# Transformer block: feed-forward, windowed and memory attention, convolution, top-k sparse attention

A Trainium2 kernel in Tile, and a series of changes to it. Each change is traced through the code, then its result is given.

The kernel keeps 512 tokens of width 1024 as eight `x` tiles and runs projections on TensorE, most of them as three matmuls over operands split into a high and a low part. Each `Attend` unit computes scores into PSUM, takes a softmax into tiles of tag `raw` with ScalarE's `Exp` and VectorE's `reciprocal`, then transposes the weights and multiplies them with the values. `pipeline` runs `scores` two units ahead of `apply`, while convolution taps are issued beside it. Temporaries share the `NBUF` slots of tag `b`, large activations use tag `y`, and weights stream through `raw`, `whi` and `wlo`. Dependencies between engines are tracked per tile access in program order, and the waits are generated from them.

## The inputs

The reference program's inputs, by name, type and shape:

~~~text
x: float32 [1, 512, 1024]
mem: float32 [1, 256, 1024]
positions: int32 [1, 512]
g_ffn1: float32 [1, 1024]
w_ffn1_gate: float32 [1, 1024, 2816]
w_ffn1_up: float32 [1, 1024, 2816]
w_ffn1_down: float32 [1, 2816, 1024]
g_mix: float32 [1, 1024]
w_in: float32 [1, 1024, 1536]
g_q: float32 [1, 64]
g_k: float32 [1, 64]
sinks: float32 [1, 8]
w_dw: float32 [1, 31, 256]
b_dw: float32 [1, 256]
g_conv_ln: float32 [1, 256]
b_conv_ln: float32 [1, 256]
g_mem: float32 [1, 1024]
w_mem_kv: float32 [1, 1024, 512]
g_mq: float32 [1, 64]
g_mk: float32 [1, 64]
w_out: float32 [1, 1024, 1024]
g_ffn2: float32 [1, 1024]
w_ffn2_gate: float32 [1, 1024, 2816]
w_ffn2_up: float32 [1, 1024, 2816]
w_ffn2_down: float32 [1, 2816, 1024]
c_2: float32 [1, 1024]
positions_2: int32 [1, 512]
ada_w_2: float32 [2, 1024, 6144]
ada_b_2: float32 [2, 6144]
norm1_g_2: float32 [2, 1024]
norm2_g_2: float32 [2, 1024]
attn_w_in_2: float32 [1, 1024, 2120]
attn_q_norm_g_2: float32 [1, 64]
attn_k_norm_g_2: float32 [1, 64]
idx_k_ln_g_2: float32 [1, 64]
idx_k_ln_b_2: float32 [1, 64]
attn_w_out_2: float32 [1, 1024, 1024]
conv_w_in_2: float32 [1, 1024, 3072]
conv_w_2: float32 [1, 3, 1024]
conv_w_out_2: float32 [1, 1024, 1024]
ffn_w_gate_2: float32 [2, 1024, 2816]
ffn_w_up_2: float32 [2, 1024, 2816]
ffn_w_down_2: float32 [2, 2816, 1024]
~~~

## The kernel

This version passes the check below. Parts that the changes do not touch are left out, as marked.

~~~python
from contextlib import ExitStack
import concourse.bass as bass
import concourse.tile as tile
from concourse import mybir
F32 = mybir.dt.float32
F32R = mybir.dt.float32r
I32 = mybir.dt.int32
AF = mybir.ActivationFunctionType
OP = mybir.AluOpType
AX = mybir.AxisListType
P = 128
T = 512
NB = 4
D = 1024
KD = 8
DFF = 2816
KF = 22
MEM = 256
HD = 64
GROUPS = ((0, 8), (8, 8), (16, 6))
EPS = 1e-6
NEG = -1e30
TAKEN = -3e38
TOPK = 128
NBUF = 21
NRAW = 6
NW = 5
HT = T // 2
HALVES = (slice(0, HT), slice(HT, T))
INV_FREQ_1 = [1.0, 0.1939227432012558, 0.03760603070259094, 0.007292664609849453, 0.0014142135623842478,
              0.00027424818836152554, 5.3182957344688475e-05, 1.0313385246263351e-05]
INV_FREQ_2 = [1.0, 0.7498942017555237, 0.5623413324356079, 0.4216965138912201, 0.3162277638912201,
              0.23713737726211548, 0.17782793939113617, 0.1333521455526352, 0.10000000149011612,
              0.0749894231557846, 0.05623413249850273, 0.04216964915394783, 0.03162277489900589,
              0.023713737726211548, 0.017782794311642647, 0.013335213996469975, 0.009999999776482582,
              0.007498942315578461, 0.005623413249850273, 0.0042169648222625256, 0.003162277629598975,
              0.0023713738191872835, 0.0017782794311642647, 0.0013335214462131262, 0.0010000000474974513,
              0.0007498941849917173, 0.000562341301701963, 0.0004216965171508491, 0.0003162277571391314,
              0.00023713737027719617, 0.00017782794020604342, 0.0001333521504420787]
NF1, NF2 = 8, 32
NF = NF1 + NF2
MAGIC = 12582912.0
INV_2PI = 0.15915494309189535
PI2_A = 6.28125
PI2_B = 0.0019350051879882812
PI2_C = 3.0199159819e-07
HALF_PI = 1.5707963267948966
PI_IN = 3.1415925
VEC = {}
# ... lines 50 to 57 left out
NVEC = _n
NCONST = 128 + 256 + NF
def body(tc, io, out, upto=None):
    nc = tc.nc
    ctx = ExitStack()
    with ctx:
        def pool(name, **kw):
            return ctx.enter_context(tc.tile_pool(name=name, **kw))
        one = pool("one", bufs=1)
        wp = pool("wp", bufs=1)
        yp = pool("yp", bufs=8)
        bp = pool("bp", bufs=NBUF)
        sp = pool("sp", bufs=1)
        pp = pool("pp", bufs=1, space=bass.MemoryType.PSUM)
        def btile(shape=(P, T), dt=F32, name="b"):
            return bp.tile(list(shape), dt, tag="b", name=name, bufs=NBUF)
        def ytile(shape=(P, NB, T), dt=F32R, name="y"):
            return yp.tile(list(shape), dt, tag="y", name=name, bufs=8)
        def small(w, name, bufs=4, dt=F32):
            return sp.tile([P, w], dt, tag=name, name=name, bufs=bufs)
        def acc(shape=(P, T), name="acc"):
            return pp.tile(list(shape), F32, tag="acc", name=name, bufs=4)
        def aux(shape=(P, T), name="aux"):
            return pp.tile(list(shape), F32, tag="aux", name=name, bufs=4)
        act = nc.scalar.activation
        tt = nc.vector.tensor_tensor
        ts = nc.vector.tensor_scalar
        stt = nc.vector.scalar_tensor_tensor
        mm = nc.tensor.matmul
        const = one.tile([P, NCONST], F32, name="const")
        vec = one.tile([P, NVEC], F32, name="vec")
        posi = one.tile([P, 2 * NB], I32, name="posi")
        nc.sync.dma_start(out=vec, in_=io["vec"])
        x = [one.tile([P, T], F32, name=f"x{k}") for k in range(KD)]
# ... lines 92 to 95 left out
        ones = one.tile([P, 1], F32, name="ones")
        nc.vector.memset(ones, 1.0)
        mhalf = one.tile([P, 64], F32, name="mhalf")
        nc.gpsimd.memset(mhalf, -0.5)
        def V(name, i=None, n=1):
            a, b = VEC[name]
            return vec[:, a:b] if i is None else vec[:, a + i:a + i + n]
        def split_hi(hi, src, scale=None, bias=None):
            if bias is not None:
                act(hi, src, AF.Identity, bias=bias)
            elif scale is not None:
                act(hi, src, AF.Copy, scale=scale)
            else:
                act(hi, src, AF.Copy)
        def split_lo(lo, src, hi, scale=None, bias=None):
            h = hi.bitcast(F32)
            if bias is not None:
                stt(out=lo, in0=src, scalar=bias, in1=h, op0=OP.add, op1=OP.subtract)
            elif scale is not None:
                stt(out=lo, in0=src, scalar=scale, in1=h, op0=OP.mult, op1=OP.subtract)
            else:
                tt(lo, src, h, op=OP.subtract)
        def split(hi, lo, src, **kw):
            split_hi(hi, src, **kw)
            split_lo(lo, src, hi, **kw)
        def weights(ap, n=1024, pool_lo=False):
            raw = wp.tile([P, 1024], F32, tag="raw", name="raw", bufs=NRAW)
            hi = wp.tile([P, 1024], F32R, tag="whi", name="whi", bufs=NW)
            lo = wp.tile([P, 1024], F32R, tag="wlo", name="wlo", bufs=NW)
            nc.sync.dma_start(out=raw[:, 0:n], in_=ap)
            split_hi(hi[:, 0:n], raw[:, 0:n])
            if pool_lo:
                nc.gpsimd.tensor_tensor(lo[:, 0:n], raw[:, 0:n], hi[:, 0:n].bitcast(F32), op=OP.subtract)
            else:
                split_lo(lo[:, 0:n], raw[:, 0:n], hi[:, 0:n])
            return hi, lo
        def mm3(o, ah, al, bh, bl, first, last):
            mm(o, ah, bh, start=first, stop=False)
            mm(o, ah, bl, start=False, stop=False)
            mm(o, al, bh, start=False, stop=last)
        def rsqrt(dst, var, n):
            nc.gpsimd.tensor_tensor(dst, var, mhalf[:, 0:n], op=OP.pow)
        def bc(ap, shape, axis):
            return ap.unsqueeze(axis).to_broadcast(list(shape))
        class Pair:
            def __init__(self, hi, lo):
                self.hi, self.lo = hi, lo
        class Chunks:
            def __init__(self, n=KD, name="h"):
                self.t = [(ytile(name=name + "hi"), ytile(name=name + "lo")) for _ in range(n // NB)]
            def hi(self, k):
                return self.t[k // NB][0][:, k % NB, :]
            def lo(self, k):
                return self.t[k // NB][1][:, k % NB, :]
        def feat_part(o, w, h, n, c, order=None):
            hi, lo = w
            order = order or range(n)
            for i, k in enumerate(order):
                r = slice(k * P, (k + 1) * P)
                mm3(o[:, c], hi[:, r], lo[:, r], h.hi(k)[:, c], h.lo(k)[:, c], i == 0, i == n - 1)
        def feat(ap, h, n=KD, halves=False, w=None, order=None):
            w = w or weights(ap, n * P)
            o = acc()
            for c in HALVES if halves else (slice(0, T),):
                feat_part(o, w, h, n, c, order)
            return o
        def toks(aps, h, cols, nb=NB, halves=False, pool_lo=False):
            o = [acc() for _ in range(nb)]
            aps = [aps[i] for i in range(4)]
            ws = [None] * 4
            for bs in (range(0, 2), range(2, 4)) if halves else (range(nb),):
                for i, ap in enumerate(aps):
                    if ws[i] is None:
                        ws[i] = weights(ap, pool_lo=pool_lo)
                    hi, lo = ws[i]
                    for j in range(2):
                        k = 2 * i + j
                        c = slice(j * cols, (j + 1) * cols)
                        for b in bs:
                            r = slice(b * P, (b + 1) * P)
                            mm(o[b][:, 0:cols], h.hi(k)[:, r], hi[:, c], start=(k == 0), stop=False)
                            mm(o[b][:, 0:cols], h.lo(k)[:, r], hi[:, c], start=False, stop=False)
                            mm(o[b][:, 0:cols], h.hi(k)[:, r], lo[:, c], start=False, stop=(k == KD - 1))
            return o
        class Norm:
            def __init__(self, g, shift=None, src=None, nt=T):
                self.g, self.shift, self.nt = g, shift, nt
                self.src = src or x
                self.ss = self.h = self.R = None
            def alloc(self):
                if self.h is None:
                    self.h = Chunks()
            def squares(self, m, c):
                if self.ss is None:
                    self.ss = btile(name="ss")
                    self.r = small(NB, "rstd")
                if m == 0:
                    act(self.ss[:, c], self.src[m][:, c], AF.Square)
                else:
                    sq = btile(name="sq")
                    act(sq[:, c], self.src[m][:, c], AF.Square)
                    tt(self.ss[:, c], self.ss[:, c], sq[:, c], op=OP.add)
            def chunk(self, m, c):
                if self.shift is None:
                    self.alloc()
                    split(self.h.hi(m)[:, c], self.h.lo(m)[:, c], self.src[m][:, c], scale=self.g[:, m:m + 1])
                else:
                    self.squares(m, c)
            def rstd(self, c):
                b0, b1 = c.start // P, c.stop // P
                s = aux([P, NB], name="ssum")
                for b in range(b0, b1):
                    mm(s[:, b:b + 1], self.ss[:, b * P:(b + 1) * P], ones, start=(b == b0), stop=(b == b1 - 1))
                v = small(NB, "var")
                ts(v[:, b0:b1], s[:, b0:b1], 1.0 / D, EPS, op0=OP.mult, op1=OP.add)
                rsqrt(self.r[:, b0:b1], v[:, b0:b1], b1 - b0)
            def wide(self, c):
                rb = aux(name="rb")
                for b in range(c.start // P, c.stop // P):
                    nc.tensor.transpose(rb[:, b * P:(b + 1) * P], self.r[:, b:b + 1].to_broadcast([P, P]), ident)
                return rb
            def late(self, wide=True):
                c = slice(0, self.nt)
                for m in range(KD):
                    self.squares(m, c)
                self.rstd(c)
                if wide:
                    self.R = btile(name="R")
                    act(self.R, self.wide(c), AF.Copy)
            def finish(self, c):
                if self.shift is None:
                    return
                self.rstd(c)
                rb = self.wide(c)
                self.alloc()
                for m in range(KD):
                    t = btile(name="nt")
                    stt(out=t[:, c], in0=self.src[m][:, c], scalar=self.g[:, m:m + 1], in1=rb[:, c], op0=OP.mult, op1=OP.mult)
                    split(self.h.hi(m)[:, c], self.h.lo(m)[:, c], t[:, c], bias=self.shift[:, m:m + 1])
        cact = one.tile([P, KD], F32, name="cact")
        mod = [one.tile([P, 48], F32, name=f"mod{i}") for i in range(2)]
        gm = [[one.tile([P, KD], F32, name=f"gm{i}{j}") for j in range(2)] for i in range(2)]
        def ada_steps():
            for i in range(2):
                for s in range(6):
                    a = [btile(name="ada") for _ in range(2)]
                    for k in range(KD):
                        raw = wp.tile([P, 1024], F32, tag="raw", name="raw", bufs=NRAW)
# ... lines 244 to 262 left out
        def ada_go(n):
            for _ in range(n):
                if next(ada, "end") == "end":
                    return
        def mod_part(i, s):
            return mod[i][:, s * KD:(s + 1) * KD]
        def project(wpieces, n, src, coef, nxt, order=None):
            s = [coef if isinstance(coef, float) else coef[:, m:m + 1] for m in range(KD)]
            def update(m, o, c):
                stt(out=x[m][:, c], in0=o[:, c], scalar=s[m], in1=x[m][:, c], op0=OP.mult, op1=OP.add)
                if nxt is not None:
                    nxt.chunk(m, c)
# ... lines 275 to 285 left out
        def ffn(norm, wg, wu, wd, coef, nxt, ada_n=0, ada_from=0, w0=None, side={}):
            h = norm.h
            for gi, (k0, n) in enumerate(GROUPS):
                hid = Chunks(name="hid")
                for m in range(k0, k0 + n):
# ... lines 291 to 294 left out
                    R = norm.R
# ... lines 296 to 327 left out
        def out_proj(w, y, coef, nxt, order=None):
            project([w[m] for m in range(KD)], KD, y, coef, nxt, order)
        cosb = one.tile([P, NB, NF], F32, name="cosb")
        sinb = one.tile([P, NB, NF], F32, name="sinb")
        t1q = [one.tile([P, NB, NF1], F32, name=f"t1q{i}") for i in range(4)]
        t1k = [one.tile([P, NB, NF1], F32, name=f"t1k{i}") for i in range(4)]
        tabs = {n: (one.tile([P, NB, HD], F32, name=f"C{n}"), one.tile([P, NB, HD], F32, name=f"S{n}")) for n in "qki"}
        def tables():
# ... lines 336 to 341 left out
            tt(ang[:, :, NF1:NF], bc(posf[:, NB:2 * NB], [P, NB, NF2], 2), bc(invf[:, NF1:NF], [P, NB, NF2], 1), op=OP.mult)
            for dst, turn in ((sinb, 0.0), (cosb, 0.25)):
                k = btile(name="turns")[:, 0:w].rearrange("p (b f) -> p b f", b=NB)
                r = btile(name="red")[:, 0:w].rearrange("p (b f) -> p b f", b=NB)
                ts(k, ang, INV_2PI, turn, op0=OP.mult, op1=OP.add)
                ts(k, k, MAGIC, None, op0=OP.add)
                ts(k, k, MAGIC, None, op0=OP.subtract)
                stt(out=r, in0=k, scalar=-PI2_A, in1=ang, op0=OP.mult, op1=OP.add)
                stt(out=r, in0=k, scalar=-PI2_B, in1=r, op0=OP.mult, op1=OP.add)
                stt(out=r, in0=k, scalar=-PI2_C, in1=r, op0=OP.mult, op1=OP.add)
                if turn:
                    ts(r, r, HALF_PI, None, op0=OP.add)
                ts(r, r, PI_IN, -PI_IN, op0=OP.min, op1=OP.max)
                act(dst, r, AF.Sin)
            s1 = [P, NB, NF1]
            for tab, g in ((t1q, "gq"), (t1k, "gk")):
# ... lines 358 to 364 left out
            for n, g in (("q", "gq2"), ("k", "gk2")):
# ... lines 366 to 368 left out
                tt(ct[:, :, 32:64], c2, gb, op=OP.mult)
                ts(st[:, :, 32:64], s2v, -1.0, None, op0=OP.mult)
                tt(st[:, :, 0:32], st[:, :, 32:64], gb, op=OP.mult)
                tt(st[:, :, 32:64], s2v, ga, op=OP.mult)
            ct, st = tabs["i"]
            nc.vector.tensor_copy(ct[:, :, 0:32], c2)
            nc.vector.tensor_copy(ct[:, :, 32:64], c2)
            ts(st[:, :, 0:32], s2v, -1.0, None, op0=OP.mult)
            nc.vector.tensor_copy(st[:, :, 32:64], s2v)
        def rope16(q, nh, tab):
            sh = [P, NB, nh, NF1]
            v = q.rearrange("p b (h d) -> p b h d", d=HD)
            a, c = v[:, :, :, 0:8], v[:, :, :, 8:16]
            n = NB * nh * NF1
            t = [btile(name="rp")[:, 0:n].rearrange("p (b h f) -> p b h f", b=NB, h=nh) for i in range(4)]
            w = [bc(tab[i], sh, 2) for i in range(4)]
            nc.gpsimd.tensor_tensor(t[0], a, w[0], op=OP.mult)
            nc.gpsimd.tensor_tensor(t[1], c, w[1], op=OP.mult)
            tt(t[2], c, w[2], op=OP.mult)
            tt(t[3], a, w[3], op=OP.mult)
            tt(a, t[0], t[1], op=OP.subtract)
            tt(c, t[2], t[3], op=OP.add)
        def rope64(dst, q, nh, tab, b, mult=None):
            ct, st = tab
            v = q.rearrange("p (h d) -> p h d", d=HD)
            o = dst.rearrange("p (h d) -> p h d", d=HD)
            t = btile(name="rt")[:, 0:nh * HD].rearrange("p (h d) -> p h d", d=HD)
            sh = [P, nh, 32]
            nc.gpsimd.tensor_tensor(t[:, :, 0:32], v[:, :, 32:64], bc(st[:, b, 0:32], sh, 1), op=OP.mult)
            nc.gpsimd.tensor_tensor(t[:, :, 32:64], v[:, :, 0:32], bc(st[:, b, 32:64], sh, 1), op=OP.mult)
            (mult or nc.vector).tensor_tensor(o, v, bc(ct[:, b, :], [P, nh, HD], 1), op=OP.mult)
            tt(o, o, t, op=OP.add)
        def head_squares(v, src, nh, scale=None):
            sq = btile(name="hsq")[:, 0:nh * HD]
            if scale is None:
                act(sq, src, AF.Square)
            else:
                act(sq, src, AF.Square, scale=scale)
            nc.vector.tensor_reduce(v, sq.rearrange("p (h d) -> p h d", d=HD), axis=AX.X, op=OP.add)
        def head_rstd(r, v):
            ts(v, v, 1.0 / HD, EPS, op0=OP.mult, op1=OP.add)
            act(r, v, AF.Sqrt)
            nc.vector.reciprocal(r, r)
            tt(v, v, r, op=OP.mult)
            tt(v, v, r, op=OP.mult)
            ts(v, v, -0.5, 1.5, op0=OP.mult, op1=OP.add)
            tt(r, r, v, op=OP.mult)
        def scale_heads(dst, src, r, nh):
            tt(dst.rearrange("p (h d) -> p h d", d=HD), src.rearrange("p (h d) -> p h d", d=HD),
               bc(r, [P, nh, HD], 2), op=OP.mult)
        def transposes(src, n, name="tp"):
            o = aux([P, NB, P], name=name)
            for i in range(n):
                nc.tensor.transpose(o[:, i, :], src[i], ident)
            return o
        def twice(dst, src, n, r=None):
            o = dst.rearrange("p (h t d) -> p h t d", t=2, d=HD)
            v = src.rearrange("p (h d) -> p h d", d=HD).unsqueeze(2).to_broadcast([P, n, 2, HD])
            if r is None:
                nc.vector.tensor_copy(o, v)
            else:
                tt(o, v, r.unsqueeze(2).unsqueeze(3).to_broadcast([P, n, 2, HD]), op=OP.mult)
        def split_twice(hi, lo, src, n, **kw):
            sh = [P, n, 2, HD]
            v = src.rearrange("p (h d) -> p h d", d=HD).unsqueeze(2).to_broadcast(sh)
            hv = hi.rearrange("p (h t d) -> p h t d", t=2, d=HD)
            lv = lo.rearrange("p (h t d) -> p h t d", t=2, d=HD)
            split_hi(hv, v, **kw)
            for i in range(n):
                split_lo(lv[:, i], v[:, i], hv[:, i], **kw)
        class Attend:
            def __init__(self, heads, qt, kget, nk, mask, sc, negsink, vget, dst, whole=False):
                self.whole = whole
                self.a = heads, qt, kget, nk, mask, sc, negsink, vget, dst
            def scores(self):
                heads, qt, kget, nk, mask, sc, negsink, vget, dst = self.a
                per = 4 if nk <= 2 * P else 2
                sb = [wp.tile([P, 1024], F32, tag="raw", name="S", bufs=NRAW) for _ in range(4 // per)]
                self.S = S = [sb[i // per][:, (i % per) * nk:(i % per + 1) * nk] for i in range(4)]
                self.src = list(S)
                hp = 2 if nk <= 2 * P else 1
                sets = [[0, 2], [1, 3]] if hp == 2 else [[i] for i in range(4)]
                mx = small(4, "mx", 6)
                for g0 in range(0, len(sets), 2):
                    two = sets[g0:g0 + 2]
                    os = [acc([P, T], name="S") for _ in two]
                    for e in range(hp):
                        c = slice(e * nk, (e + 1) * nk)
                        for step in range(3):
                            for g, o in zip(two, os):
                                qh, ql = qt(heads[g[e]])
                                kh, kl = kget(heads[g[e]])
                                mm(o[:, c], (qh, qh, ql)[step], (kh, kl, kh)[step], start=(e == 0 and step == 0),
                                   stop=(e == hp - 1 and step == 2), skip_group_check=True)
                        for g, o in zip(two, os):
                            i = g[e]
                            if mask is not None:
                                nc.vector.tensor_tensor_reduce(out=S[i], in0=o[:, c], in1=mask, scale=1.0, scalar=TAKEN,
                                                               op0=OP.add, op1=OP.max, accum_out=mx[:, i:i + 1])
                            else:
                                nc.vector.tensor_reduce(mx[:, i:i + 1], o[:, c], axis=AX.X, op=OP.max)
                                self.src[i] = o[:, c]
                self.negm = negm = small(4, "negm", 6)
                stt(out=negm, in0=mx, scalar=-1.0, in1=sc, op0=OP.mult, op1=OP.mult)
                if negsink is not None:
                    tt(negm, negm, negsink, op=OP.min)
            def weigh(self):
                heads, qt, kget, nk, mask, sc, negsink, vget, dst = self.a
                S, negm = self.S, self.negm
                den = small(4, "den", 6)
                for i in range(4):
                    act(S[i], self.src[i], AF.Exp, scale=sc[:, i:i + 1], bias=negm[:, i:i + 1], accum_out=den[:, i:i + 1])
                if negsink is not None:
                    e = small(4, "es", 6)
                    tt(e, negm, negsink, op=OP.subtract)
                    act(e, e, AF.Exp)
                    tt(den, den, e, op=OP.add)
                rec = small(4, "rec", 6)
                nc.vector.reciprocal(rec, den)
                for i in range(4):
                    ts(S[i], S[i], rec[:, i:i + 1], None, op0=OP.mult)
            def apply(self):
                heads, qt, kget, nk, mask, sc, negsink, vget, dst = self.a
                S = self.S
                nkb = nk // P
                y = aux(name="y")
                for j0 in range(0, nkb, 2):
                    if self.whole:
                        w = wp.tile([P, 2, T], F32, tag="wlo", name="pt", bufs=NW)
                    else:
                        hi = wp.tile([P, 2, T], F32R, tag="whi", name="pthi", bufs=NW)
                        lo = wp.tile([P, 2, T], F32R, tag="wlo", name="ptlo", bufs=NW)
                    for j in range(j0, min(j0 + 2, nkb)):
                        pt = transposes([S[i][:, j * P:(j + 1) * P] for i in range(4)], 4, name="pT")
                        if self.whole:
                            if j % 2:
                                nc.vector.tensor_copy(w[:, j - j0, :], pt.rearrange("p h q -> p (h q)"))
                            else:
                                act(w[:, j - j0, :], pt.rearrange("p h q -> p (h q)"), AF.Copy)
                            for n, (c, v) in enumerate(vget(heads, j)):
                                mm(y[:, c], v, w[:, j - j0, c], start=(j == 0 and n == 0), stop=(j == nkb - 1),
                                   skip_group_check=True)
                            continue
                        split(hi[:, j - j0, :], lo[:, j - j0, :], pt.rearrange("p h q -> p (h q)"))
                        for n, (c, vh, vl) in enumerate(vget(heads, j)):
                            ph, pl = hi[:, j - j0, c], lo[:, j - j0, c]
                            mm(y[:, c], vh, ph, start=(j == 0 and n == 0), stop=False, skip_group_check=True)
                            mm(y[:, c], vl, ph, start=False, stop=False, skip_group_check=True)
                            mm(y[:, c], vh, pl, start=False, stop=(j == nkb - 1), skip_group_check=True)
                yv = y.rearrange("p (c t q) -> p c t q", c=2, t=2)
                for t in range(2):
                    f = slice(t * HD, (t + 1) * HD)
                    split(dst.hi[f], dst.lo[f], yv[f, :, t, :])
        def pipeline(units, ahead=2, side=None):
            n = len(units)
            made = {}
            for u in range(n + ahead):
                if u < n:
                    made[u] = units[u]()
                    made[u].scores()
                if 0 <= u - ahead + 1 < n:
                    made[u - ahead + 1].weigh()
                if 0 <= u - ahead < n:
                    made[u - ahead].apply()
                    made[u - ahead] = None
                if side is not None:
                    side(u)
        mkt = Pair(btile((P, 2, MEM), F32R, "mkthi"), btile((P, 2, MEM), F32R, "mktlo"))
        mv = btile((P, 2, MEM), F32, "mv")
        class MemH:
            t = []
            @staticmethod
            def hi(k):
                return MemH.t[k // 2][0][:, k % 2, :]
            @staticmethod
            def lo(k):
                return MemH.t[k // 2][1][:, k % 2, :]
        def memory_kv():
# ... lines 547 to 554 left out
            for m in range(KD):
                nmem.chunk(m, slice(0, MEM))
            nmem.late(wide=False)
            o = toks(io["w_mem_kv"], MemH, T, nb=2)
            for b in range(2):
                r = nmem.r[:, b:b + 1]
                mk = btile(name="mk")[:, 0:MEM]
                act(mk, o[b][:, 0:MEM], AF.Copy, scale=r)
                act(mv[:, b, :], o[b][:, MEM:2 * MEM], AF.Copy, scale=r)
                rk = small(16, "rhead")[:, 0:4]
                head_squares(rk, mk, 4)
                ts(rk, rk, 1.0 / HD, EPS, op0=OP.mult, op1=OP.add)
                rsqrt(rk, rk, 4)
                scale_heads(mk, mk, rk, 4)
                tp = transposes([mk[:, j * P:(j + 1) * P] for j in range(2)], 2)
                s = slice(b * P, (b + 1) * P)
                split(mkt.hi[:, :, s], mkt.lo[:, :, s], tp[:, 0:2, :], scale=V("g_mk"))
        norm_ffn1 = Norm(V("g_ffn1"))
        for m in range(KD):
# ... lines 574 to 579 left out
        act(cact, V("c"), AF.Silu)
        norm_mix = Norm(V("g_mix"))
        ffn(norm_ffn1, io["w_ffn1_gate"], io["w_ffn1_up"], io["w_ffn1_down"], 0.5, norm_mix, ada_n=2, ada_from=2, w0=w0, side={3: memory_kv, 10: tables})
        cacc = []
        def conv_in(i, halves):
            gp = feat(io["w_u"][2 * i], norm_mix.h, halves=halves)
            if norm_mix.R is None:
                norm_mix.late()
            R = norm_mix.R
            sg = btile(name="sg")
            tt(sg, gp, R, op=OP.mult)
            act(sg, sg, AF.Sigmoid)
            tt(sg, sg, R, op=OP.mult)
            ap = feat(io["w_u"][2 * i + 1], norm_mix.h)
            pad = sp.tile([P, 30 + T], F32, tag="pad", name="pad", bufs=2)
            nc.gpsimd.memset(pad[:, 0:30], 0.0)
            tt(pad[:, 30:30 + T], sg, ap, op=OP.mult)
            ca = btile(name="cacc")
            ts(ca, pad[:, 0:T], V("w_dw", i * 31), V("b_dw", i), op0=OP.mult, op1=OP.add)
            cacc.append((ca, pad, i))
        def conv_taps(i, a, b):
            ca, pad, _ = cacc[i]
            for t in range(a, b):
                stt(out=ca, in0=pad[:, t:t + T], scalar=V("w_dw", i * 31 + t), in1=ca, op0=OP.mult, op1=OP.add)
        conv_in(0, True)
        conv_in(1, False)
        vat = ytile((P, NB, 256), F32, name="vat")
        qat, qbt = ytile(dt=F32, name="qat"), ytile(dt=F32, name="qbt")
        ktt = ytile(name="ktt")
        kt = Pair(ktt[:, 0:2, :], ktt[:, 2:4, :])
        nsink = small(8, "nsink", 1)
        ts(nsink, V("sinks"), -1.0, None, op0=OP.mult)
        qa = [qat[:, b, :] for b in range(NB)]
        qb = [qbt[:, b, :] for b in range(NB)]
        hq, hk = small(NB * 8, "hq", 1), small(NB * 6, "hk", 1)
        rq, rk = small(NB * 8, "rq", 1), small(NB * 6, "rk", 1)
        o = toks(io["w_kmv"], norm_mix.h, T)
        for b in range(NB):
            act(qb[b][:, 0:384], o[b][:, 0:384], AF.Copy, scale=norm_mix.r[:, b:b + 1])
        rope16(qbt[:, :, 0:128], 2, t1k)
        for b in range(NB):
            act(vat[:, b, :].rearrange("p (h t d) -> p h t d", t=2, d=HD),
                o[b][:, 384:512].rearrange("p (h d) -> p h d", d=HD).unsqueeze(2).to_broadcast([P, 2, 2, HD]),
                AF.Copy, scale=norm_mix.r[:, b:b + 1])
            head_squares(hk[:, b * 6:b * 6 + 6], o[b][:, 0:384], 6, scale=norm_mix.r[:, b:b + 1])
        head_rstd(rk, hk)
        for b in range(NB):
            kn = btile(name="kn")
            twice(kn[:, 0:256], qb[b][:, 0:128], 2, rk[:, b * 6:b * 6 + 2])
            tk = transposes([kn[:, 0:128], kn[:, 128:256]], 2)
            s = slice(b * P, (b + 1) * P)
            split(kt.hi[:, :, s], kt.lo[:, :, s], tk[:, 0:2, :], scale=V("gk_rest"))
        ts(rk, rk, HD ** -0.5, None, op0=OP.mult)
        o = toks(io["w_q"], norm_mix.h, T)
        for b in range(NB):
            act(qa[b], o[b], AF.Copy, scale=norm_mix.r[:, b:b + 1])
        rope16(qat, 8, t1q)
        for b in range(NB):
            head_squares(hq[:, b * 8:b * 8 + 8], o[b], 8, scale=norm_mix.r[:, b:b + 1])
        head_rstd(rq, hq)
        ts(rq, rq, HD ** -0.5, None, op0=OP.mult)
        yc = Chunks(name="ya")
        def half_of(h):
            return slice((h % 2) * HD, (h % 2 + 1) * HD)
        def swa_units(b):
            s = slice(b * P, (b + 1) * P)
            nk = P if b == 0 else 2 * P
            k0 = max(b - 1, 0)
            made = {}
            def queries():
                if not made:
                    tq = transposes([qa[b][:, j * P:(j + 1) * P] for j in range(4)], 4)
                    made["q"] = Pair(btile((P, NB, P), F32R, "qthi"), btile((P, NB, P), F32R, "qtlo"))
                    split(made["q"].hi, made["q"].lo, tq, scale=V("gq_rest"))
                    tk = transposes([qb[b][:, 128:256], qb[b][:, 256:384]], 2)
                    made["m"] = Pair(btile((P, 2, P), F32R, "mqthi"), btile((P, 2, P), F32R, "mqtlo"))
                    split(made["m"].hi, made["m"].lo, tk[:, 0:2, :], scale=V("g_mq"))
            def q_of(h):
                return made["q"].hi[half_of(h), h // 2, :], made["q"].lo[half_of(h), h // 2, :]
            def k_of(h):
                c = slice(k0 * P, k0 * P + nk)
                return kt.hi[half_of(h), h // 4, c], kt.lo[half_of(h), h // 4, c]
            def v_of(hs, j):
                c = slice((hs[0] // 4) * P, (hs[0] // 4 + 1) * P)
                return [(slice(0, T), vat[:, k0 + j, c])]
            def mq_of(h):
                return made["m"].hi[half_of(h), h // 2, :], made["m"].lo[half_of(h), h // 2, :]
            def mk_of(h):
                return mkt.hi[half_of(h), h // 2, :], mkt.lo[half_of(h), h // 2, :]
            def mv_of(hs, j):
                return [(slice(i * 256, (i + 1) * 256), mv[:, j, i * P:(i + 1) * P]) for i in range(2)]
            def window(g):
                def unit():
                    queries()
                    d = Pair(yc.t[0][0][:, 2 * g:2 * g + 2, s], yc.t[0][1][:, 2 * g:2 * g + 2, s])
                    return Attend(list(range(4 * g, 4 * g + 4)), q_of, k_of, nk, causal if b == 0 else band,
                                  rq[:, b * 8 + 4 * g:b * 8 + 4 * g + 4], nsink[:, 4 * g:4 * g + 4], v_of, d, whole=True)
                return unit
            def memory():
                queries()
                return Attend([0, 1, 2, 3], mq_of, mk_of, MEM, None, rk[:, b * 6 + 2:b * 6 + 6], None, mv_of,
                              Pair(yc.t[1][0][:, 2:4, s], yc.t[1][1][:, 2:4, s]), whole=True)
            return [memory, window(0), window(1)]
        pipeline([u for b in range(NB) for u in swa_units(b)],
                 side=lambda u: [conv_taps(i, 1 + 3 * u, min(31, 4 + 3 * u)) for i in range(2)] if u < 10 else None)
        back = [aux(name="back") for _ in range(2)]
        for b in range(NB):
            s = slice(b * P, (b + 1) * P)
            tc_ = transposes([cacc[i][0][:, s] for i in range(2)], 2)
            st = small(6, "bst")
            nc.vector.bn_stats(out=st, in_=tc_[:, 0:2, :].rearrange("p a b -> p (a b)"))
            mvr = small(2, "bagg")
            nc.vector.bn_aggr(out=mvr, in_=st)
            rs = small(1, "brs")
            ts(rs, mvr[:, 1:2], EPS, None, op0=OP.add)
            rsqrt(rs, rs, 1)
            xn = btile(name="xn")[:, 0:256]
            ts(xn, tc_[:, 0:2, :].rearrange("p a b -> p (a b)"), mvr[:, 0:1], rs, op0=OP.subtract, op1=OP.mult)
            for i in range(2):
                nc.tensor.transpose(back[i][:, s], xn[:, i * P:(i + 1) * P], ident)
        for i in range(2):
            z = btile(name="z")
            act(z, back[i], AF.Silu, scale=V("g_ln", i), bias=V("b_ln", i))
            split(yc.hi(4 + i), yc.lo(4 + i), z)
        norm_ffn2 = Norm(V("g_ffn2"))
        out_proj(io["w_out"], yc, 1.0, norm_ffn2, order=(6, 7, 4, 5, 0, 1, 2, 3))
        n1 = Norm(gm[0][0], shift=mod_part(0, 0))
        ffn(norm_ffn2, io["w_ffn2_gate"], io["w_ffn2_up"], io["w_ffn2_down"], 0.5, n1, ada_n=3)
        h = n1.h
        qit = Pair(ytile(name="qithi"), ytile(name="qitlo"))
        kit = Pair(btile(dt=F32R, name="kithi"), btile(dt=F32R, name="kitlo"))
        wi = one.tile([P, NB, 8], F32, name="wi")
        o = toks(io["w_qi"], h, T, halves=True)
        for b in range(NB):
            s = slice(b * P, (b + 1) * P)
            q = btile(name="qi")
            act(q, o[b], AF.Copy)
            qr = btile(name="qir")
            rope64(qr, q, 8, tabs["i"], b)
# ... lines 719 to 721 left out
        kw = btile(name="kw")
        act(kw, o, AF.Copy)
        kwt = transposes([kw[:, b * P:(b + 1) * P] for b in range(NB)], NB)
        for b in range(NB):
            s = slice(b * P, (b + 1) * P)
            act(wi[:, b, :], kwt[:, b, 64:72], AF.Copy, scale=8 ** -0.5 * 64 ** -0.5)
            st = small(6, "bst")
            nc.vector.bn_stats(out=st, in_=kwt[:, b, 0:64])
            mvr = small(2, "bagg")
            nc.vector.bn_aggr(out=mvr, in_=st)
            rs = small(1, "brs")
            ts(rs, mvr[:, 1:2], EPS, None, op0=OP.add)
            rsqrt(rs, rs, 1)
            kn = small(64, "kin", 2)
            ts(kn, kwt[:, b, 0:64], mvr[:, 0:1], rs, op0=OP.subtract, op1=OP.mult)
            tt(kn, kn, V("gi"), op=OP.mult)
            tt(kn, kn, V("bi"), op=OP.add)
# ... lines 739 to 746 left out
        for b in range(1, NB):
            nk = (b + 1) * P
            s = slice(b * P, (b + 1) * P)
            w = btile(name="score")[:, 0:nk]
            for hh in range(8):
                f = slice((hh % 2) * HD, (hh % 2 + 1) * HD)
                so = aux(name="si")[:, 0:nk]
                mm3(so, qit.hi[f, hh // 2, s], qit.lo[f, hh // 2, s], kit.hi[f, 0:nk], kit.lo[f, 0:nk], True, True)
                r = btile(name="relu")[:, 0:nk]
                act(r, so, AF.Relu)
                if hh == 0:
                    ts(w, r, wi[:, b, 0:1], None, op0=OP.mult)
                else:
                    stt(out=w, in0=r, scalar=wi[:, b, hh:hh + 1], in1=w, op0=OP.mult, op1=OP.add)
            tt(w[:, b * P:nk], w[:, b * P:nk], causal, op=OP.add)
            sel.append(w)
            masks.append(w)
        def topk_rounds():
            for w in sel:
                for _ in range(TOPK // 8):
                    m8 = small(8, "m8", 2)
                    nc.vector.max(out=m8, in_=w)
                    nc.vector.match_replace(out=w, in_to_replace=m8, in_values=w, imm_value=TAKEN)
                    yield
                ts(w, w, 0.5 * TAKEN, NEG, op0=OP.is_gt, op1=OP.mult)
        rounds = topk_rounds()
        def rounds_go(n):
            for _ in range(n):
                if next(rounds, "end") == "end":
                    return
        kt2 = Pair(ytile(name="kt2hi"), ytile(name="kt2lo"))
        v2 = [Pair(btile(dt=F32R, name="v2hi"), btile(dt=F32R, name="v2lo")) for _ in range(NB)]
        ks = []
# ... lines 780 to 813 left out
        def dsa_units(b, i):
# ... lines 815 to 817 left out
            def queries():
                if not made:
                    tq = transposes([q2[i][:, b, j * P:(j + 1) * P] for j in range(4)], 4)
                    made["q"] = Pair(btile((P, NB, P), F32R, "qt2hi"), btile((P, NB, P), F32R, "qt2lo"))
                    split(made["q"].hi, made["q"].lo, tq)
            def q_of(h_):
                return made["q"].hi[half_of(h_), (h_ // 2) % 4, :], made["q"].lo[half_of(h_), (h_ // 2) % 4, :]
            def k_of(h_):
                return kt2.hi[half_of(h_), h_ // 4, 0:nk], kt2.lo[half_of(h_), h_ // 4, 0:nk]
            def v_of(hs, j):
                c = slice((hs[0] // 4) * P, (hs[0] // 4 + 1) * P)
                return [(slice(0, T), v2[j].hi[:, c], v2[j].lo[:, c])]
            def four(g):
                def unit():
                    queries()
                    hs = list(range(8 * i + 4 * g, 8 * i + 4 * g + 4))
                    d = Pair(yd.t[i][0][:, 2 * g:2 * g + 2, s], yd.t[i][1][:, 2 * g:2 * g + 2, s])
                    return Attend(hs, q_of, k_of, nk, masks[b][:, 0:nk], sq2[:, i * 32 + b * 8 + 4 * g:i * 32 + b * 8 + 4 * g + 4], None, v_of, d)
                return unit
# ... lines 837 to 845 left out
        for m in range(KD):
# ... lines 847 to 850 left out
            pad = sp.tile([P, 30 + T], F32, tag="pad", name="pad", bufs=2)
# ... lines 852 to 867 left out
    def feat(w):
        k, m = w.shape
        return c(w.reshape(k // P, P, m // P, P).transpose(2, 1, 0, 3).reshape(m // P, P, k))
    def toks(w):
        n = w.shape[1]
        return c(w.reshape(4, 2, P, n).transpose(0, 2, 1, 3).reshape(4, P, 2 * n))
    def down(w):
        return feat(w)
    def cols(v):
        return v.reshape(-1, P).T
    def rows(v):
        return np.broadcast_to(v.reshape(1, -1), (P, v.size))
# ... lines 880 to 933 left out
def kernel(**inputs):
    import numpy as np
    import concourse.bacc as bacc
    from concourse.bass_utils import run_bass_kernel_spmd
    arrays = layout(inputs)
    nc = bacc.Bacc("TRN2", target_bir_lowering=False, num_devices=1)
    io = {n: nc.dram_tensor(n, a.shape, mybir.dt.from_np(a.dtype), kind="ExternalInput").ap() for n, a in arrays.items()}
    out = nc.dram_tensor("out_0_dram", (D, T), F32, kind="ExternalOutput").ap()
    with tile.TileContext(nc) as tc:
        body(tc, io, out)
    r = run_bass_kernel_spmd(nc, [arrays], core_ids=[0])
    return np.ascontiguousarray(r.results[0]["out_0_dram"].T)[None]
~~~

## The check

Each version is built for the chip and then run in the instruction-level simulator with its race detector on. The run must end, and the outputs must be finite and agree with the reference within bounds. A version can fail by a data race (a PSUM bank conflict among them), a semaphore race, a deadlock, NaN or inf, wrong values, a read of memory that it has not written, or a refusal by the build. The simulator fills memory that was never written with NaN and refuses most reads of bytes that still belong to an earlier tile. Tile gives a tile its slot at its first write; tiles of one tag take their slots in the order in which the code first writes them, while other ready work may be reordered; a deadlock over slots is found when the kernel is built.

## Change 1, to the kernel above

This one passes the check and is taken as given; some later changes start from it.

~~~diff
--- before.py
+++ after.py
@@ -22,7 +22,8 @@
 NEG = -1e30
 TAKEN = -3e38
 TOPK = 128
-NBUF = 21
+NBUF = 19
+AH = 1
 NRAW = 6
 NW = 5
 HT = T // 2
@@ -437,8 +438,8 @@
             for i in range(n):
                 split_lo(lv[:, i], v[:, i], hv[:, i], **kw)
         class Attend:
-            def __init__(self, heads, qt, kget, nk, mask, sc, negsink, vget, dst, whole=False):
-                self.whole = whole
+            def __init__(self, heads, qt, kget, nk, mask, sc, negsink, vget, dst, whole=False, act_heads=2):
+                self.whole, self.act_heads = whole, act_heads
                 self.a = heads, qt, kget, nk, mask, sc, negsink, vget, dst
             def scores(self):
                 heads, qt, kget, nk, mask, sc, negsink, vget, dst = self.a
@@ -486,7 +487,10 @@
                 rec = small(4, "rec", 6)
                 nc.vector.reciprocal(rec, den)
                 for i in range(4):
-                    ts(S[i], S[i], rec[:, i:i + 1], None, op0=OP.mult)
+                    if i < self.act_heads:
+                        act(S[i], S[i], AF.Copy, scale=rec[:, i:i + 1])
+                    else:
+                        ts(S[i], S[i], rec[:, i:i + 1], None, op0=OP.mult)
             def apply(self):
                 heads, qt, kget, nk, mask, sc, negsink, vget, dst = self.a
                 S = self.S
@@ -616,12 +620,13 @@
         o = toks(io["w_kmv"], norm_mix.h, T)
         for b in range(NB):
             act(qb[b][:, 0:384], o[b][:, 0:384], AF.Copy, scale=norm_mix.r[:, b:b + 1])
+        for b in range(NB):
+            head_squares(hk[:, b * 6:b * 6 + 6], qb[b][:, 0:384], 6)
         rope16(qbt[:, :, 0:128], 2, t1k)
         for b in range(NB):
             act(vat[:, b, :].rearrange("p (h t d) -> p h t d", t=2, d=HD),
                 o[b][:, 384:512].rearrange("p (h d) -> p h d", d=HD).unsqueeze(2).to_broadcast([P, 2, 2, HD]),
                 AF.Copy, scale=norm_mix.r[:, b:b + 1])
-            head_squares(hk[:, b * 6:b * 6 + 6], o[b][:, 0:384], 6, scale=norm_mix.r[:, b:b + 1])
         head_rstd(rk, hk)
         for b in range(NB):
             kn = btile(name="kn")
@@ -633,9 +638,9 @@
         o = toks(io["w_q"], norm_mix.h, T)
         for b in range(NB):
             act(qa[b], o[b], AF.Copy, scale=norm_mix.r[:, b:b + 1])
+        for b in range(NB):
+            head_squares(hq[:, b * 8:b * 8 + 8], qa[b], 8)
         rope16(qat, 8, t1q)
-        for b in range(NB):
-            head_squares(hq[:, b * 8:b * 8 + 8], o[b], 8, scale=norm_mix.r[:, b:b + 1])
         head_rstd(rq, hq)
         ts(rq, rq, HD ** -0.5, None, op0=OP.mult)
         yc = Chunks(name="ya")
@@ -673,12 +678,12 @@
                     queries()
                     d = Pair(yc.t[0][0][:, 2 * g:2 * g + 2, s], yc.t[0][1][:, 2 * g:2 * g + 2, s])
                     return Attend(list(range(4 * g, 4 * g + 4)), q_of, k_of, nk, causal if b == 0 else band,
-                                  rq[:, b * 8 + 4 * g:b * 8 + 4 * g + 4], nsink[:, 4 * g:4 * g + 4], v_of, d, whole=True)
+                                  rq[:, b * 8 + 4 * g:b * 8 + 4 * g + 4], nsink[:, 4 * g:4 * g + 4], v_of, d, whole=True, act_heads=AH)
                 return unit
             def memory():
                 queries()
                 return Attend([0, 1, 2, 3], mq_of, mk_of, MEM, None, rk[:, b * 6 + 2:b * 6 + 6], None, mv_of,
-                              Pair(yc.t[1][0][:, 2:4, s], yc.t[1][1][:, 2:4, s]), whole=True)
+                              Pair(yc.t[1][0][:, 2:4, s], yc.t[1][1][:, 2:4, s]), whole=True, act_heads=AH)
             return [memory, window(0), window(1)]
         pipeline([u for b in range(NB) for u in swa_units(b)],
                  side=lambda u: [conv_taps(i, 1 + 3 * u, min(31, 4 + 3 * u)) for i in range(2)] if u < 10 else None)
~~~

## Change 2, on top of change 1

~~~diff
--- before.py
+++ after.py
@@ -683,7 +683,7 @@
             def memory():
                 queries()
                 return Attend([0, 1, 2, 3], mq_of, mk_of, MEM, None, rk[:, b * 6 + 2:b * 6 + 6], None, mv_of,
-                              Pair(yc.t[1][0][:, 2:4, s], yc.t[1][1][:, 2:4, s]), whole=True, act_heads=AH)
+                              Pair(yc.t[1][0][:, 2:4, s], yc.t[1][1][:, 2:4, s]), whole=True)
             return [memory, window(0), window(1)]
         pipeline([u for b in range(NB) for u in swa_units(b)],
                  side=lambda u: [conv_taps(i, 1 + 3 * u, min(31, 4 + 3 * u)) for i in range(2)] if u < 10 else None)
~~~

The change drops `act_heads=AH` from the `memory` units, so that ScalarE scales two of their four heads by `rec` instead of one. Two things are to be checked: whether `act` with `AF.Copy` and `scale=rec[:, i:i + 1]` gives `S[1]` the same values as `ts`, and whether the transposes in `apply` are ordered after the writes of both engines to the tile that `S` shares.

In a memory unit `nk` is `MEM`, 256, so `per` is 4 and `S[1]` is columns 256:512 of a single `raw` tile. `act` with `AF.Exp` fills it from PSUM, and `reciprocal` writes `rec`. The Trainium skill, in "ScalarE: Activation LUTs", gives the activation as `func(scale * in + bias)` in fp32, with a per-partition pointer allowed as scale, and lists copy in every table set. With `AF.Copy` and `rec[:, 1:2]` this is the same fp32 product per partition that `ts` forms.

In the scaling step ScalarE now writes columns 0:512 and VectorE columns 512:1024, which are disjoint. Each transpose in `apply` reads 128 columns of one head, and that read is a tracked dependency on the head's last writer, whichever engine it is. ScalarE's two copies wait for `rec`, which waits through `den` for the four earlier `Exp` calls and for a slot that earlier units free, so the waits run one way. No tile is added, and the `raw` slot is released only after all accessors. The transposes see four normalised heads.

Verdict: it passes the check.

Result: the version passed the check.

## Change 3, on top of change 1

~~~diff
--- before.py
+++ after.py
@@ -678,7 +678,7 @@
                     queries()
                     d = Pair(yc.t[0][0][:, 2 * g:2 * g + 2, s], yc.t[0][1][:, 2 * g:2 * g + 2, s])
                     return Attend(list(range(4 * g, 4 * g + 4)), q_of, k_of, nk, causal if b == 0 else band,
-                                  rq[:, b * 8 + 4 * g:b * 8 + 4 * g + 4], nsink[:, 4 * g:4 * g + 4], v_of, d, whole=True, act_heads=AH)
+                                  rq[:, b * 8 + 4 * g:b * 8 + 4 * g + 4], nsink[:, 4 * g:4 * g + 4], v_of, d, whole=True)
                 return unit
             def memory():
                 queries()
~~~

The change drops `act_heads=AH` from the `window` units, so that ScalarE scales two of their four heads by `rec` instead of one. Two things are to be checked: whether the in-place `act` on `S[1]` follows both its `Exp` and the `reciprocal` into `rec`, and whether `S[1]` keeps its values for either key width `nk` when `AF.Copy` with a scale replaces `ts`.

`weigh` issues four in-place `Exp` calls, which write `S[i]` and the columns of `den`. The sink term follows: VectorE forms `e`, ScalarE exponentiates it, `tt(den, den, e, op=OP.add)` adds it, and `nc.vector.reciprocal(rec, den)` closes the chain. The new copy on `S[1]` reads both `S[1]` and `rec[:, 1:2]`, so two tracked read-after-write dependencies place it after its `Exp` and after the reciprocal. Everything it waits for stands earlier in the code and needs nothing from it.

With `b == 0` the width `nk` is 128 and `S[1]` is columns 128:256; otherwise `nk` is 256 and it is columns 256:512. In both cases `per` is 4, the four slices are disjoint, and the copy covers exactly the range that `ts` covered. Its scale is one fp32 value per partition, multiplied once per element. `negm` is the smaller of the negated scaled maximum and `negsink`, so one exponent is zero, `den` is about one or more and `rec` is finite. The transposes read the same normalised weights.

Verdict: it passes the check.

Result: the version passed the check.

## Change 4, on top of change 2

~~~diff
--- before.py
+++ after.py
@@ -22,7 +22,7 @@
 NEG = -1e30
 TAKEN = -3e38
 TOPK = 128
-NBUF = 19
+NBUF = 21
 AH = 1
 NRAW = 6
 NW = 5
@@ -620,13 +620,12 @@
         o = toks(io["w_kmv"], norm_mix.h, T)
         for b in range(NB):
             act(qb[b][:, 0:384], o[b][:, 0:384], AF.Copy, scale=norm_mix.r[:, b:b + 1])
-        for b in range(NB):
-            head_squares(hk[:, b * 6:b * 6 + 6], qb[b][:, 0:384], 6)
         rope16(qbt[:, :, 0:128], 2, t1k)
         for b in range(NB):
             act(vat[:, b, :].rearrange("p (h t d) -> p h t d", t=2, d=HD),
                 o[b][:, 384:512].rearrange("p (h d) -> p h d", d=HD).unsqueeze(2).to_broadcast([P, 2, 2, HD]),
                 AF.Copy, scale=norm_mix.r[:, b:b + 1])
+            head_squares(hk[:, b * 6:b * 6 + 6], qb[b][:, 0:384], 6)
         head_rstd(rk, hk)
         for b in range(NB):
             kn = btile(name="kn")
@@ -638,9 +637,9 @@
         o = toks(io["w_q"], norm_mix.h, T)
         for b in range(NB):
             act(qa[b], o[b], AF.Copy, scale=norm_mix.r[:, b:b + 1])
+        rope16(qat, 8, t1q)
         for b in range(NB):
             head_squares(hq[:, b * 8:b * 8 + 8], qa[b], 8)
-        rope16(qat, 8, t1q)
         head_rstd(rq, hq)
         ts(rq, rq, HD ** -0.5, None, op0=OP.mult)
         yc = Chunks(name="ya")
~~~

The change restores `NBUF` to 21 and moves the `head_squares` calls for `hk` and `hq` after the `rope16` calls, still reading `qb[b]` and `qa[b]`. Two things are to be checked: whether 21 slots of tag `b` fit in SBUF beside the other pools, and whether `rope16` with `t1k` and `t1q` leaves each head's sum of squares as the reference norm needs it.

A slot of tag `b` holds 512 fp32 values, 2048 bytes per partition, so 21 slots take 43,008 bytes, 4096 more than 19. The kernel first shown declares the same pools with `NBUF = 21`, and nothing here adds a tag or enlarges a tile: `hsq` still comes from `btile`. The memory fits.

`rope16` replaces `a` by `t[0] - t[1]` and `c` by `t[2] + t[3]`, 16 of the 64 elements of a head. The sum of squares would survive a bare rotation, but the tables are filled under `(t1q, "gq")` and `(t1k, "gk")` and carry gains. The remaining gains enter later, through `gk_rest` and `gq_rest`, after the norms have been computed, so the norm is over ungained heads.

Both `head_squares` calls now stand after the rewrite and read gained elements. The key side meets this first: columns 0 and 1 of each block in `hk` become factors that `twice` multiplies into `kn`. The query side, later in the code, spoils all 32 columns of `hq`, hence `rq`, the softmax scale. The window scores come out wrong.

Verdict: it gives wrong values.

Result: the version gave wrong values.

~~~text
output 0 (1, 512, 1024): relative error 6.563e-01 (under 2e-2 is asked for); farthest at (0, 172, 871): 19.63446807861328 for -276.8680419921875
~~~
